# A change to a kernel

A Trainium2 kernel in Tile. Each change is traced through the code before it is run; then its result is given, and at the end why.

## The inputs

From the reference program:

~~~python
D_MODEL = 2048
BATCH = 1
SEQ = 128
DEPTH = 1
DEC_BATCH = 1
DEC_SEQ = 512
PAST_LEN = 128
GRID_W = 64
N_HEADS = 8
QK_NOPE_DIM = 128
ROPE_DIM = 64
V_DIM = 128
KV_RANK = 256
ATTN_W = N_HEADS * V_DIM
CONV_W = D_MODEL - ATTN_W
CONV_K = 3
Q_COLS = N_HEADS * (QK_NOPE_DIM + ROPE_DIM)
IN_COLS = Q_COLS + KV_RANK + ROPE_DIM + 3 * CONV_W
D_FF = -(-8 * D_MODEL // (3 * 256)) * 256
Q_BLOCK = 128
ROPE_THETA = 10000.0
EPS = 1e-6
kernel_name = "hybrid_mla_shortconv_diffusion_step"
_drawn_inputs = setup_inputs
def setup_inputs(seed: int = 0) -> dict:
    key = jax.random.key(seed)
    ks = jax.random.split(key, 24)
    f32 = jnp.float32
    def nrm(k, shape, s=1.0):
        return jax.random.normal(k, shape, f32) * s
    def gain(k, shape):
        return 1.0 + 0.05 * jax.random.normal(k, shape, f32)
    return {
        'x_prompt': nrm(ks[0], (BATCH, SEQ, D_MODEL)),
        'x_sample': nrm(ks[1], (DEC_BATCH, DEC_SEQ, D_MODEL)),
        'cache_ckv': nrm(ks[2], (DEC_BATCH, DEPTH, PAST_LEN, KV_RANK)),
        'cache_krope': nrm(ks[3], (DEC_BATCH, DEPTH, PAST_LEN, ROPE_DIM)),
        'c': nrm(ks[4], (DEC_BATCH, D_MODEL)),
        'c_ctx': nrm(ks[5], (D_MODEL,)),
        'w_ada': nrm(ks[6], (DEPTH, D_MODEL, 6 * D_MODEL), 0.5 * D_MODEL ** -0.5),
        'b_ada': nrm(ks[7], (DEPTH, 6 * D_MODEL), 0.02),
        'g_norm1': gain(ks[8], (DEPTH, D_MODEL)),
        'w_in': nrm(ks[9], (DEPTH, D_MODEL, IN_COLS), D_MODEL ** -0.5),
        'g_kv': gain(ks[10], (DEPTH, KV_RANK)),
        'w_uk': nrm(ks[11], (DEPTH, KV_RANK, N_HEADS, QK_NOPE_DIM), KV_RANK ** -0.5),
        'w_uv': nrm(ks[12], (DEPTH, KV_RANK, N_HEADS, V_DIM), KV_RANK ** -0.5),
        'w_conv': nrm(ks[13], (DEPTH, CONV_K, CONV_W), CONV_K ** -0.5),
        'g_attn_out': gain(ks[14], (DEPTH, ATTN_W)),
        'g_conv_out': gain(ks[15], (DEPTH, CONV_W)),
        'w_out': nrm(ks[16], (DEPTH, D_MODEL, D_MODEL), D_MODEL ** -0.5),
        'g_norm2': gain(ks[17], (DEPTH, D_MODEL)),
        'w_gate_up': nrm(ks[18], (DEPTH, D_MODEL, 2 * D_FF), D_MODEL ** -0.5),
        'w_down': nrm(ks[19], (DEPTH, D_FF, D_MODEL), D_FF ** -0.5),
        'g_final': gain(ks[20], (D_MODEL,)),
    }
def setup_inputs(seed=0):
    import zlib
    import numpy as np
    out = dict(_drawn_inputs(seed))
    spreads = {}
    factors = {'cache_krope': 3.351, 'g_attn_out': 5.654, 'g_conv_out': 5.62, 'g_norm2': 4.099}
    for name, (base, spread) in spreads.items():
        noise = np.random.default_rng([zlib.crc32(name.encode()), seed]).standard_normal(out[name].shape)
        drawn = base * np.exp(spread * noise) if base else spread * noise
        out[name] = __import__('jax').numpy.asarray(drawn.astype(out[name].dtype))
    for name, factor in factors.items():
        out[name] = (out[name] * factor).astype(out[name].dtype)
    return out
~~~

## The kernel

This version passes the check below. Lines that stand in the diff are not repeated here, as marked.

~~~python
from contextlib import ExitStack
import numpy as np
import concourse.bacc as bacc
import concourse.bass as bass
import concourse.tile as tile
from concourse import mybir
from concourse.bass_utils import run_bass_kernel_spmd
F32 = mybir.dt.float32
F32R = mybir.dt.float32r
AF = mybir.ActivationFunctionType
ALU = mybir.AluOpType
AX = mybir.AxisListType
P = 128
D = 2048
KT = D // P
NH = 8
NOPE = 128
ROPE = 64
KVR = 256
CW = 1024
DFF = 5632
NMID = DFF // P
CHUNK = 4
NCH = NMID // CHUNK
S = 512
C = 128
QK = NOPE + ROPE
# ... lines 28 to 40 stand in the diff
def build(nc, a):
    with tile.TileContext(nc) as tc, ExitStack() as es:
        pool = es.enter_context(tc.tile_pool(name="sb", bufs=1))
# ... lines 44 to 56 stand in the diff
        return psum.tile([P, 512], F32, name="psB", tag="psB", bufs=2)
    def sam(t):
# ... lines 59 to 81 stand in the diff
        if len(dims) == 2:
            ap = ap.rearrange("p (a b) -> p a b", a=dims[0])
        return ap
# ... lines 85 to 109 stand in the diff
        V.tensor_tensor(tt, oo, oo, op=ALU.mult)
# ... lines 111 to 160 stand in the diff
            T.transpose(pb[:, 256 + v * P:256 + (v + 1) * P], ev[:, v * P:(v + 1) * P], ident)
        col = pb[:, 256:512].rearrange("p (v j x) -> p j v x", v=2, j=4)[:, :, :, 0]
# ... lines 163 to 218 stand in the diff
        for q in range(4):
            i, o_ = 32 * q, 32 * (q ^ 1)
            V.tensor_tensor(t[o_:o_ + 32], sam(p)[i:i + 32], sin[i:i + 32], op=ALU.mult)
        V.tensor_tensor(sam(o), sam(o), t, op=ALU.add)
        A.copy(pro(o), pro(p))
        return o
    ckv_h, ckv_l = [R(F32R, (P, 640)) for _ in range(2)], [R(F32R, (P, 640)) for _ in range(2)]
    ckvp = pool.tile([P, 2, C], F32, name="ckvp")
    ssq = R()
    add_sq(ssq, part[0], True)
    add_sq(ssq, part[1], False)
    rk = rstd(ssq, KVR)
    ctx = cst("ctx", 2, P)
    for i in range(2):
        n = R()
        V.scalar_tensor_tensor(n, part[i], cst("gkv")[:, i:i + 1], rk, op0=ALU.mult, op1=ALU.mult)
        split(ckv_h[i][:, 0:128], ckv_l[i][:, 0:128], ctx[:, i, :])
        split(two(ckv_h[i][:, 128:640], 256), two(ckv_l[i][:, 128:640], 256), sam(n))
        A.copy(two(ckvp[:, i, :], 64), pro(n))
    nc.scalar.dma_start(a["o_ckv"], ckvp)
    kr_h, kr_l = R(F32R, (P, 640)), R(F32R, (P, 640))
    ko = rope(part[2])
    split(kr_h[:, 0:128], kr_l[:, 0:128], cst("ctxkr"))
# ... lines 242 to 309 stand in the diff
            pb = psB()
            pv = pb.rearrange("p (t e d) -> p t e d", t=2, e=2)
            for t in range(t0, t0 + n):
# ... lines 313 to 321 stand in the diff
        for r in range(2):
            T.matmul(pb[:, 0:256], ckvp[:, r, :], raw[:, 1, r, :], start=r == 0, stop=r == 1)
        vp = small([P, 256], "vp")
# ... lines 325 to 487 stand in the diff
    col = np.tile(np.arange(GRID_W, dtype=np.float32), rows)
    nf = ROPE // 4
    inv = np.float32(10000.0) ** (-np.arange(nf, dtype=np.float32) / np.float32(nf))
    ang = np.concatenate([row[:, None] * inv, col[:, None] * inv], axis=-1).astype(np.float32)
    cos, sin = np.cos(ang).T, np.sin(ang).T
    return np.ascontiguousarray(np.stack([np.concatenate([cos] * 4), np.concatenate([sin, -sin] * 2)])
                                .reshape(2, P, 2, 256).astype(np.float32))
def _arrays(i):
    i = {k: np.asarray(v) for k, v in i.items()}
    d = {}
    xs, xp = i["x_sample"][0], i["x_prompt"][0]
    x = np.concatenate([xs[:256], xp[:64], xs[256:], xp[64:]])
    d["x"] = np.ascontiguousarray(x.T.reshape(KT, P, 2, 320))
    dup = lambda v: np.repeat(_feat(v)[:, :, None], 2, axis=2).reshape(P, -1)
# ... lines 502 to 530 stand in the diff
    d["w_out"] = _cols(np.concatenate([wo[CW:], wo[:CW]]), KT)
    gu = i["w_gate_up"][0].reshape(D, 2, NMID, P).transpose(0, 2, 1, 3).reshape(D, -1)
    d["w_gu"] = _cols(gu, 2 * NMID)
# ... lines 534 to 540 stand in the diff
    aps = {n: nc.dram_tensor(n, v.shape, F32, kind="ExternalInput").ap() for n, v in arrays.items()}
    for n, s in _OUTS.items():
# ... lines 543 to 549 stand in the diff
    kr = np.ascontiguousarray(res["o_kr"].T)[None, None]
    return yp, ys, ckv, kr
~~~

## The check

Each version is built for the chip and then run in the instruction-level simulator with its race detector on. The run must end, and the outputs must be finite and agree with the reference within bounds. A version can fail by a data race, a semaphore race, a deadlock, NaN or inf, wrong values, a read of memory that it has not written, or a refusal by the build. The simulator fills memory that was never written with NaN and refuses most reads of bytes that still belong to an earlier tile. Tile gives a tile its slot at its first write; tiles of one tag take their slots in the order in which the code first writes them, while other ready work may be reordered; a deadlock over slots is found when the kernel is built.

## Change 1, to the kernel above

~~~diff
--- before.py
+++ after.py
@@ -28,13 +28,18 @@
 SCALE = QK ** -0.5
 EPS = 1e-6
 GRID_W = 64
-NR = 61
-NEARLY = 8
+NR = 66
+NFILL = 6
+NW = 4
+ADA_LOW = 400
+FILL_LOW = 600
+NEARLY = 10
+GROUPS = [[0]] + [[k, k + 1] for k in range(1, 15, 2)] + [[15]]
 _OFF = {}
 _n = 0
-for _name, _w in (("cc", 2 * KT), ("bada", 2 * 96), ("g1", 2 * KT), ("g2", 2 * KT), ("gkv", 2),
+for _name, _w in (("bada", 2 * 96), ("g1", 2 * KT), ("g2", 2 * KT), ("gkv", 2),
                   ("gattn", 8), ("gconv", 8), ("gfin", KT), ("wconv", 24), ("ident", P),
-                  ("ctx", 2 * P), ("ctxkr", P)):
+                  ("ctx", 2 * P), ("ctxkr", P), ("sel", 4)):
     _OFF[_name] = (_n, _n + _w)
     _n += _w
 NCONST = _n
@@ -44,13 +49,17 @@
         psum = es.enter_context(tc.tile_pool(name="ps", bufs=1, space=bass.MemoryType.PSUM))
         _emit(nc, tc, pool, psum, a)
 def _emit(nc, tc, pool, psum, a):
-    V, A, T = nc.vector, nc.scalar, nc.tensor
+    V, A, T, G = nc.vector, nc.scalar, nc.tensor, nc.gpsimd
     def R(dtype=F32, shape=(P, 2, 320), name="r"):
         return pool.tile(list(shape), dtype, name=name, tag="R", bufs=NR)
     def Wt(kind, shape, dtype):
-        return pool.tile(list(shape), dtype, name=kind, tag=kind, bufs=3)
+        return pool.tile(list(shape), dtype, name=kind, tag=kind, bufs=3 if kind == "wr" else NW)
     def small(shape, name, bufs=2, dtype=F32):
         return pool.tile(list(shape), dtype, name=name, tag=name, bufs=bufs)
+    def aw():
+        return pool.tile([P, 512], F32, name="aw", tag="aw", bufs=5)
+    def xin():
+        return pool.tile([P, 2, 320], F32, name="xin", tag="xin", bufs=3)
     def psA():
         return psum.tile([P, 2, 512], F32, name="psA", tag="psA", bufs=3)
     def psB():
@@ -59,23 +68,33 @@
         return t[:, :, 0:256]
     def pro(t):
         return t[:, :, 256:320]
+    def row(t):
+        return t[:, :, 0:320]
     def two(ap, n):
         return ap.rearrange("p (j n) -> p j n", j=2)
+    PARTS = ((0, sam), (1, pro))
     def split(hi, lo, src):
         A.copy(hi, src)
         V.tensor_tensor(lo, src, hi.bitcast(F32), op=ALU.subtract)
-    def load_split(src, shape):
+    def split_mul(hi, lo, src, s):
+        A.mul(hi, src, s)
+        V.scalar_tensor_tensor(lo, src, s, hi.bitcast(F32), op0=ALU.mult, op1=ALU.subtract)
+    def load(src, shape):
         raw = Wt("wr", shape, F32)
         nc.sync.dma_start(raw, src)
+        return raw
+    def wsplit(raw):
+        shape = raw.shape
         hi, lo = Wt("wh", shape, F32R), Wt("wl", shape, F32R)
         split(hi, lo, raw)
         return hi, lo
-    def mm3(out, wh, wl, xh, xl, first, last):
-        for i, (w, x) in enumerate(((wh, xh), (wh, xl), (wl, xh))):
-            for j in range(2):
-                T.matmul(out[:, j, 0:320], w, x[:, j, :], start=first and i == 0, stop=last and i == 2)
+    def mm3(out, w, x, first, last, n=320, halves=(0, 1)):
+        for i, (p, q) in enumerate(((0, 0), (0, 1), (1, 0))):
+            for j in halves:
+                T.matmul(out[:, j, 0:n], w[p], x[q][:, j, 0:n], start=first and i == 0, stop=last and i == 2)
+    cc = pool.tile([P, KT, 2], F32, name="cc")
+    nc.sync.dma_start(cc, a["cc"])
     const = pool.tile([P, NCONST], F32, name="const")
-    nc.sync.dma_start(const, a["const"])
     def cst(name, *dims):
         lo, hi = _OFF[name]
         ap = const[:, lo:hi]
@@ -85,25 +104,24 @@
     ident = cst("ident")
     bada = cst("bada", 96, 2)
     ones = pool.tile([P, P], F32, name="ones")
-    nc.gpsimd.memset(ones, 1.0)
+    G.memset(ones, 1.0)
     eps = pool.tile([P, 1], F32, name="eps")
-    nc.gpsimd.memset(eps, EPS)
+    G.memset(eps, EPS)
     sc = pool.tile([P, KT, 2], F32, name="sc")
-    A.activation(sc, cst("cc", KT, 2), AF.Silu)
     scp = R(F32, (P, KT, 32))
-    nc.gpsimd.memset(scp, 0.0)
+    G.memset(scp, 0.0)
+    A.activation(sc, cc, AF.Silu)
     A.copy(scp[:, :, 0:2], sc)
-    mod1 = pool.tile([P, 2, KT, 2], F32, name="mod1")
+    mod1 = pool.tile([P, KT, 2, 2], F32, name="mod1")
     mod2 = pool.tile([P, 64, 2], F32, name="mod2")
-    def rstd(ssq, width, out=None, sl=slice(0, 320)):
+    def rstd(ssq, width, halves=(0, 1), out=None):
         out = out or R()
-        n = sl.stop - sl.start
+        hs = slice(halves[0], halves[-1] + 1)
         ps = psA()
-        pv = ps[:, :, 0:n]
-        for j in range(2):
-            T.matmul(ps[:, j, 0:n], ones, ssq[:, j, sl], start=True, stop=True)
+        for j in halves:
+            T.matmul(ps[:, j, 0:320], ones, ssq[:, j, :], start=True, stop=True)
         v, t = R(), R()
-        vv, tt, oo = v[:, :, 0:n], t[:, :, 0:n], out[:, :, sl]
+        pv, vv, tt, oo = ps[:, hs, 0:320], v[:, hs, :], t[:, hs, :], out[:, hs, :]
         A.activation(tt, pv, AF.Ln, bias=eps, scale=1.0 / width)
         V.tensor_scalar(vv, pv, 1.0 / width, EPS, op0=ALU.mult, op1=ALU.add)
         A.activation(oo, tt, AF.Exp, scale=-0.5)
@@ -111,50 +129,47 @@
         V.scalar_tensor_tensor(tt, tt, -0.5, vv, op0=ALU.mult, op1=ALU.mult)
         V.scalar_tensor_tensor(oo, tt, 1.5, oo, op0=ALU.add, op1=ALU.mult)
         return out
-    def add_sq(acc, t, first):
+    def add_sq(acc, t, first, e=G):
         if first:
             A.activation(acc, t, AF.Square)
         else:
             q = R()
-            A.activation(q, t, AF.Square)
-            V.tensor_tensor(acc, acc, q, op=ALU.add)
+            qv = q if len(t.shape) == 3 else q[:, 0, :]
+            A.activation(qv, t, AF.Square)
+            e.tensor_tensor(acc, acc, qv, op=ALU.add)
     def ada1(g):
         pb = psB()
         for q in range(8):
-            w = pool.tile([P, 2, 512], F32, name="ada", tag="ada", bufs=3)
+            w = aw()
             nc.sync.dma_start(w, a["ada1"][g, q])
-            for kk in range(2):
-                k = 2 * q + kk
-                for j in range(4):
-                    T.matmul(pb[32 * j:32 * j + 32, 0:P], scp[:, k, :], w[:, kk, j * P:(j + 1) * P],
-                             start=k == 0, stop=k == KT - 1)
+            w = two(w, 256)
+            for j in range(4):
+                kk = j // 2
+                T.matmul(pb[32 * j:32 * j + 32, 0:P], scp[:, 2 * q + kk, :], w[:, kk, (j % 2) * P:(j % 2 + 1) * P],
+                         start=q == 0, stop=q == 7)
+        if g == 0:
+            nc.sync.dma_start(const, a["const"])
         ev = small([P, 256], "ev")
         A.copy(ev[:, 0:P], pb[:, 0:P])
-        T.transpose(pb[:, 256:384], ev[:, 0:P], ident)
-        col = pb[:, 256:384].rearrange("p (j x) -> p j x", x=32)[:, :, 0:2]
-        ks = slice(2 * g, 2 * g + 2)
-        V.tensor_tensor(mod1[:, 0, ks, :], col[:, 0:2, :], bada[:, ks, :], op=ALU.add)
-        t = small([P, 2, 2], "t22")
-        V.tensor_tensor(t, col[:, 2:4, :], bada[:, KT + 2 * g:KT + 2 * g + 2, :], op=ALU.add)
-        V.tensor_scalar(t, t, 1.0, None, op0=ALU.add)
-        V.tensor_tensor(mod1[:, 1, ks, :], t, cst("g1", KT, 2)[:, ks, :], op=ALU.mult)
+        T.matmul(pb[:, 256:260], ev[:, 0:P], cst("sel"), start=True, stop=True)
+        b = const[:, _OFF["bada"][0]:_OFF["bada"][0] + 64].rearrange("p (s k v) -> p k s v", s=2, v=2)[:, g]
+        V.tensor_tensor(mod1[:, g], two(pb[:, 256:260], 2), b, op=ALU.add)
+        V.scalar_tensor_tensor(mod1[:, g, 1], mod1[:, g, 1], 1.0, cst("g1", KT, 2)[:, g, :], op0=ALU.add, op1=ALU.mult)
     def ada2(b):
-        acc = pool.tile([P, 2, 512], F32, name="acc", tag="acc", bufs=1)
-        for q in range(8):
-            w = pool.tile([P, 2, 512], F32, name="ada", tag="ada", bufs=3)
-            nc.sync.dma_start(w, a["ada2"][b, q])
-            for kk in range(2):
-                k = 2 * q + kk
-                for v in range(2):
-                    if k == 0:
-                        V.tensor_scalar(acc[:, v, :], w[:, kk, :], sc[:, k, v:v + 1], None, op0=ALU.mult)
-                    else:
-                        V.scalar_tensor_tensor(acc[:, v, :], w[:, kk, :], sc[:, k, v:v + 1], acc[:, v, :],
-                                               op0=ALU.mult, op1=ALU.add)
+        acc = [R(F32, (P, 512)) for _ in range(2)]
+        for k in range(KT):
+            w = aw()
+            nc.sync.dma_start(w, a["ada2"][b, k])
+            for v in range(2):
+                if k == 0:
+                    V.tensor_scalar(acc[v], w, sc[:, k, v:v + 1], None, op0=ALU.mult)
+                else:
+                    V.scalar_tensor_tensor(acc[v], w, sc[:, k, v:v + 1], acc[v], op0=ALU.mult, op1=ALU.add)
         pb = psB()
-        for j in range(4):
-            T.matmul(pb[32 * j:32 * j + 32, 0:256], ones[:, 0:32], acc[:, :, j * P:(j + 1) * P],
-                     start=True, stop=True)
+        for v in range(2):
+            for j in range(4):
+                T.matmul(pb[32 * j:32 * j + 32, v * P:(v + 1) * P], ones[:, 0:32], acc[v][:, j * P:(j + 1) * P],
+                         start=True, stop=True)
         ev = small([P, 256], "ev")
         A.copy(ev, pb[:, 0:256])
         for v in range(2):
@@ -163,56 +178,72 @@
         fs = slice(4 * b, 4 * b + 4)
         V.tensor_tensor(mod2[:, fs, :], col, bada[:, 32 + 4 * b:36 + 4 * b, :], op=ALU.add)
         if 8 <= b < 12:
-            V.tensor_scalar(mod2[:, fs, :], mod2[:, fs, :], 1.0, None, op0=ALU.add)
             g = cst("g2", KT, 2)[:, 4 * (b - 8):4 * (b - 8) + 4, :]
-            V.tensor_tensor(mod2[:, fs, :], mod2[:, fs, :], g, op=ALU.mult)
+            V.scalar_tensor_tensor(mod2[:, fs, :], mod2[:, fs, :], 1.0, g, op0=ALU.add, op1=ALU.mult)
     todo2 = list(range(16))
     def ada2_some(n, upto=16):
         for _ in range(n):
             if todo2 and todo2[0] < upto:
-                ada2(todo2.pop(0))
+                with tc.high_priority(offset=-ADA_LOW):
+                    ada2(todo2.pop(0))
+    def modulate(xk, sh, sc_, hl=None):
+        hi, lo = hl or (R(F32R, (P, 2, 322)), R(F32R, (P, 2, 322)))
+        for v, f in PARTS:
+            split_mul(f(hi), f(lo), f(xk), sc_[:, v:v + 1])
+        split(hi[:, :, 320:322], lo[:, :, 320:322], sh.unsqueeze(2).broadcast_to([P, 2, 2]))
+        return hi, lo
+    def scaled(ps, r):
+        t, c2 = R(), small([P, 2], "c2", 4)
+        V.tensor_tensor(t, row(ps), r, op=ALU.mult)
+        V.tensor_copy(c2, ps[:, :, 320])
+        return t, c2
+    def finish(ps, r):
+        t, c2 = scaled(ps, r)
+        o = R()
+        for v, f in PARTS:
+            A.activation(f(o), f(t), AF.Identity, bias=c2[:, v:v + 1])
+        return o
+    hs = []
+    part = [None] * NEARLY
+    ssq = R()
     ada1(0)
-    xt = []
-    ssq = R()
-    for k in range(KT):
-        t = R()
-        nc.sync.dma_start(t, a["x"][k])
-        xt.append(t)
-        add_sq(ssq, t, k == 0)
+    xq = list(range(KT))
+    def load_x(n):
+        for _ in range(n):
+            if xq:
+                k = xq.pop(0)
+                t = xin()
+                nc.sync.dma_start(t, a["x"][k])
+                xt[k] = t
+                add_sq(ssq, t, k == 0)
+    xt = {}
+    load_x(1)
+    for gi, ks in enumerate(GROUPS):
+        ws = {}
+        for k in ks:
+            if k not in xt:
+                load_x(1)
+            hs.append(modulate(xt.pop(k), mod1[:, k, 0], mod1[:, k, 1]))
+            for i in range(2):
+                raw = load(a["w_early"][k, i], (P, 5, P))
+                ws[k, i] = R(F32R, (P, 5, P)), R(F32R, (P, 5, P))
+                split(*ws[k, i], raw)
+            if k + 1 < KT:
+                ada1(k + 1)
+        for m in range(NEARLY):
+            ps = psA()
+            for k in ks:
+                mm3(ps, [t[:, m % 5, :] for t in ws[k, m // 5]], hs[k], k == ks[0], k == ks[-1], 322)
+            if gi == 0:
+                part[m] = R(F32, (P, 2, 322))
+                V.tensor_copy(part[m], ps[:, :, 0:322])
+            else:
+                V.tensor_tensor(part[m], ps[:, :, 0:322], part[m], op=ALU.add)
     r1 = rstd(ssq, D)
-    def modulate(xk, r, sh, sc_):
-        xr, h = R(), R()
-        V.tensor_tensor(xr, xk, r, op=ALU.mult)
-        hi, lo = R(F32R), R(F32R)
-        for v, f in ((0, sam), (1, pro)):
-            A.activation(f(h), f(xr), AF.Identity, bias=sh[:, v:v + 1], scale=sc_[:, v:v + 1])
-        split(hi, lo, h)
-        return hi, lo
     cos, sin = R(F32, (P, 2, 256)), R(F32, (P, 2, 256))
-    hh, hl = [], []
-    part = [None] * NEARLY
-    for g in range(8):
-        if g + 1 < 8:
-            ada1(g + 1)
-        if g == 6:
-            nc.sync.dma_start(cos, a["rope"][0])
-            nc.sync.dma_start(sin, a["rope"][1])
-        for k in (2 * g, 2 * g + 1):
-            hi, lo = modulate(xt[k], r1, mod1[:, 0, k, :], mod1[:, 1, k, :])
-            hh.append(hi)
-            hl.append(lo)
-        ws = [load_split(a["w_early"][g, i], (P, 2, 4, P)) for i in range(2)]
-        for m in range(NEARLY):
-            wh, wl = ws[m // 4]
-            ps = psA()
-            for kk in range(2):
-                mm3(ps, wh[:, kk, m % 4, :], wl[:, kk, m % 4, :], hh[2 * g + kk], hl[2 * g + kk],
-                    kk == 0, kk == 1)
-            if g == 0:
-                part[m] = R()
-                V.tensor_copy(part[m], ps[:, :, 0:320])
-            else:
-                V.tensor_tensor(part[m], ps[:, :, 0:320], part[m], op=ALU.add)
+    nc.sync.dma_start(cos, a["rope"][0])
+    nc.sync.dma_start(sin, a["rope"][1])
+    part = [finish(p, r1) for p in part]
     def rope(p):
         o, t = R(), R(F32, (P, 2, 256))
         V.tensor_tensor(sam(o), sam(p), cos, op=ALU.mult)
@@ -242,68 +273,65 @@
     split(two(kr_h[:, 128:640], 256), two(kr_l[:, 128:640], 256), sam(ko))
     krp = [pool.tile([P, C], F32, name=f"krp{i}") for i in range(2)]
     for i in range(2):
-        nc.gpsimd.memset(krp[i], 0.0)
+        G.memset(krp[i], 0.0)
         A.copy(two(krp[i][64 * i:64 * i + 64, :], 64), pro(ko)[64 * i:64 * i + 64])
     nc.scalar.dma_start(a["o_kr"], krp[0][0:64, :])
     qr = [rope(part[3 + i]) for i in range(4)]
-    qn = [part[7]]
-    def proj(name, idx, xh, xl, ps):
-        for i in range(2):
-            wh, wl = load_split(a[name][idx, i], (P, 8, P))
+    qn = part[7:]
+    del part, cos, sin, ko
+    def proj(w, xs, pieces=(0, 1), n=320):
+        ps = psA()
+        for i in pieces:
+            raw = load(w[i], (P, 8, P))
             for kk in range(8):
-                k = 8 * i + kk
-                mm3(ps, wh[:, kk, :], wl[:, kk, :], xh[k], xl[k], k == 0, k == KT - 1)
-        return ps[:, :, 0:320]
+                if kk % 4 == 0:
+                    ws = wsplit(raw[:, kk:kk + 4, :])
+                mm3(ps, [t[:, kk % 4, :] for t in ws], xs[8 * i + kk], i == pieces[0] and kk == 0,
+                    i == pieces[-1] and kk == 7, n)
+        return ps
     wcv = cst("wconv", 8, 3)
     conv = []
     cssq = R()
     for c in range(8):
-        u = R()
-        A.copy(u, proj("w_rest", 3 * c, hh, hl, psA()))
-        pg = proj("w_rest", 3 * c + 1, hh, hl, psA())
+        u = finish(proj(a["w_rest"][3 * c], hs, n=322), r1)
+        t, c2 = scaled(proj(a["w_rest"][3 * c + 1], hs, n=322), r1)
         z, y = R(F32, (P, 640)), R(F32, (P, 640))
-        V.tensor_tensor(two(z[:, 0:S], 256), sam(pg), sam(u), op=ALU.mult)
-        V.tensor_tensor(two(z[:, S:640], 64), pro(pg), pro(u), op=ALU.mult)
+        for v, f, zz in ((0, sam, two(z[:, 0:S], 256)), (1, pro, two(z[:, S:640], 64))):
+            V.scalar_tensor_tensor(zz, f(t), c2[:, v:v + 1], f(u), op0=ALU.add, op1=ALU.mult)
         A.mul(y, z, wcv[:, c, 1:2])
         for lo, hi in ((0, S), (S, 640)):
             V.scalar_tensor_tensor(y[:, lo + 1:hi], z[:, lo:hi - 1], wcv[:, c, 0:1], y[:, lo + 1:hi],
                                    op0=ALU.mult, op1=ALU.add)
             V.scalar_tensor_tensor(y[:, lo:hi - 1], z[:, lo + 1:hi], wcv[:, c, 2:3], y[:, lo:hi - 1],
                                    op0=ALU.mult, op1=ALU.add)
-        pb_ = proj("w_rest", 3 * c + 2, hh, hl, psA())
+        t, c2 = scaled(proj(a["w_rest"][3 * c + 2], hs, n=322), r1)
         o = R()
-        V.tensor_tensor(sam(o), sam(pb_), two(y[:, 0:S], 256), op=ALU.mult)
-        V.tensor_tensor(pro(o), pro(pb_), two(y[:, S:640], 64), op=ALU.mult)
+        for v, f, yy in ((0, sam, two(y[:, 0:S], 256)), (1, pro, two(y[:, S:640], 64))):
+            V.scalar_tensor_tensor(f(o), f(t), c2[:, v:v + 1], yy, op0=ALU.add, op1=ALU.mult)
         conv.append(o)
         add_sq(cssq, o, c == 0)
         ada2_some(1)
-    for h in range(1, NH):
-        t = R()
-        A.copy(t, proj("w_rest", 23 + h, hh, hl, psA()))
-        qn.append(t)
+    for h in range(len(qn), NH):
+        qn.append(finish(proj(a["w_rest"][24 + h - (NEARLY - 7)], hs, n=322), r1))
         if h % 3 == 0:
             ada2_some(1)
-    del hh, hl
+    del hs
     def kv_pair(pr):
-        raw = Wt("wr", (P, 2, 2, 256), F32)
-        nc.sync.dma_start(raw, a["w_kv"][pr])
-        hi, lo = Wt("wh", (P, 2, 2, 256), F32R), Wt("wl", (P, 2, 2, 256), F32R)
-        split(hi, lo, raw)
-        res = []
-        for e in range(2):
+        raw = load(a["w_kv"][pr], (P, 2, 2, 256))
+        uk, uv = wsplit(raw[:, 0]), wsplit(raw[:, 1])
+        def keys(e):
             cs = slice(e * P, (e + 1) * P)
             ps = psA()
             for r in range(2):
-                mm3(ps, hi[:, 0, r, cs], lo[:, 0, r, cs], two(ckv_h[r], 320), two(ckv_l[r], 320),
-                    r == 0, r == 1)
+                mm3(ps, [t[:, r, cs] for t in uk], (two(ckv_h[r], 320), two(ckv_l[r], 320)), r == 0, r == 1)
             kh, kl = R(F32R), R(F32R)
-            split(kh, kl, ps[:, :, 0:320])
+            split(kh, kl, row(ps))
             pb = psB()
             for r in range(2):
                 T.matmul(pb[:, 0:C], raw[:, 0, r, cs], ckvp[:, r, :], start=r == 0, stop=r == 1)
-            kp = small([P, C], "kp", 4)
+            kp = small([P, C], "kp")
             A.copy(kp, pb[:, 0:C])
-            res.append([kh, kl, kp])
+            return kh, kl, kp
         vh, vl = [R(F32R, (P, 5, P)) for _ in range(2)], [R(F32R, (P, 5, P)) for _ in range(2)]
         for t0 in (0, 2, 4):
             n = min(2, 5 - t0)
@@ -313,9 +341,9 @@
                 out = pb[:, (t - t0) * 256:(t - t0 + 1) * 256]
                 ts = slice(t * P, (t + 1) * P)
                 for r in range(2):
-                    T.matmul(out, ckv_h[r][:, ts], hi[:, 1, r, :], start=r == 0, stop=False)
-                    T.matmul(out, ckv_h[r][:, ts], lo[:, 1, r, :], start=False, stop=False)
-                    T.matmul(out, ckv_l[r][:, ts], hi[:, 1, r, :], start=False, stop=r == 1)
+                    T.matmul(out, ckv_h[r][:, ts], uv[0][:, r, :], start=r == 0, stop=False)
+                    T.matmul(out, ckv_h[r][:, ts], uv[1][:, r, :], start=False, stop=False)
+                    T.matmul(out, ckv_l[r][:, ts], uv[0][:, r, :], start=False, stop=r == 1)
             for e in range(2):
                 split(vh[e][:, t0:t0 + n, :], vl[e][:, t0:t0 + n, :], pv[:, 0:n, e, :])
         pb = psB()
@@ -325,163 +353,226 @@
         A.copy(vp, pb[:, 0:256])
         qp = small([P, C], "qrp")
         A.mul(two(qp, 64), pro(qr[pr]), SCALE)
-        for e in range(2):
-            res[e] += [vh[e], vl[e], vp[:, e * P:(e + 1) * P], qp]
-        return res
+        return keys, [(vh[e], vl[e], vp[:, e * P:(e + 1) * P]) for e in range(2)], qp
     def q_split(h):
         pr, e = h // 2, h % 2
         qh, ql, qs = R(F32R, (P, S)), R(F32R, (P, S)), R(F32R, (P, S))
-        src = sam(qn[h])
-        A.activation(two(qh, 256), src, AF.Copy, scale=SCALE)
-        V.scalar_tensor_tensor(two(ql, 256), src, SCALE, two(qh, 256).bitcast(F32), op0=ALU.mult, op1=ALU.subtract)
+        split_mul(two(qh, 256), two(ql, 256), sam(qn[h]), SCALE)
         a0, b0 = 64 * e, 64 * (1 - e)
-        src = sam(qr[pr])[a0:a0 + 64]
-        hi = two(qs[a0:a0 + 64, :], 256)
-        A.activation(hi, src, AF.Copy, scale=SCALE)
-        V.scalar_tensor_tensor(two(qs[b0:b0 + 64, :], 256), src, SCALE, hi.bitcast(F32), op0=ALU.mult, op1=ALU.subtract)
+        split_mul(two(qs[a0:a0 + 64, :], 256), two(qs[b0:b0 + 64, :], 256), sam(qr[pr])[a0:a0 + 64], SCALE)
         qp = small([P, C], "qnp")
         A.mul(two(qp, 64), pro(qn[h]), SCALE)
         return qh, ql, qs, qp
-    def softmax(s, pr_, n):
+    anchor = [None, None]
+    def softmax(s, p):
         nm, sm = small([P, 1], "nm", 4), small([P, 1], "sm", 4)
-        if n == 640:
-            V.tensor_reduce(nm, s, axis=AX.XY, op=ALU.max, negate=True)
-        else:
-            V.tensor_reduce(nm, s, axis=AX.X, op=ALU.max, negate=True)
-        A.activation(pr_, s, AF.Exp, bias=nm, accum_out=sm)
+        anchor[1] = V.tensor_reduce(nm, s, axis=AX.XY if len(s.shape) == 3 else AX.X, op=ALU.max, negate=True)
+        anchor[0] = A.activation(p, s, AF.Exp, bias=nm, accum_out=sm)
         V.reciprocal(sm, sm)
-        V.tensor_scalar(pr_, pr_, sm, None, op0=ALU.mult)
+        A.mul(p, p, sm)
     attn = []
     assq = R()
-    def scores(h, kv, q):
-        kh, kl, kp, vh, vl, vp, qrp = kv
+    def scores(h, k, q, qrp, j):
+        kh, kl, kp = k
         qh, ql, qs, qnp = q
         out = []
-        for t in range(4):
+        for t in (2 * j, 2 * j + 1):
             ts = slice(t * P, (t + 1) * P)
             ps = psA()
             for i, (st, mv) in enumerate(((qh, kh), (qh, kl), (ql, kh), (qs, two(kr_h, 320)), (qs, two(kr_l, 320)))):
-                for j in range(2):
-                    T.matmul(ps[:, j, 0:320], st[:, ts], mv[:, j, :], start=i == 0, stop=i == 4)
+                for i2 in range(2):
+                    T.matmul(ps[:, i2, 0:320], st[:, ts], mv[:, i2, :], start=i == 0, stop=i == 4)
             p = R()
-            softmax(ps[:, :, 0:320], p, 640)
+            softmax(row(ps), p)
+            out.append(p.rearrange("p a b -> p (a b)"))
+        if j:
+            pb = psB()
+            T.matmul(pb[:, 0:C], qnp, kp, start=True, stop=False)
+            T.matmul(pb[:, 0:C], qrp, krp[h % 2], start=False, stop=True)
+            p = small([P, C], "pp")
+            softmax(pb[:, 0:C], p)
             out.append(p)
-        pb = psB()
-        T.matmul(pb[:, 0:C], qnp, kp, start=True, stop=False)
-        T.matmul(pb[:, 0:C], qrp, krp[h % 2], start=False, stop=True)
-        p = small([P, C], "pp")
-        softmax(pb[:, 0:C], p, C)
-        out.append(p)
         return out
-    def values(h, kv, pr_):
-        kh, kl, kp, vh, vl, vp, qrp = kv
-        o = R()
+    def values(h, v, j, p):
+        vh, vl, vp = v
+        if j == 0:
+            attn.append(R())
+        o = attn[h]
         po = psA()
-        for kt in range(5):
+        for k0 in (0, 2, 4):
+            n = min(2, 5 - k0)
             pb = psB()
-            for t in range(4):
-                T.transpose(pb[:, t * P:(t + 1) * P], pr_[t].rearrange("p a b -> p (a b)")[:, kt * P:(kt + 1) * P], ident)
-            ph, pl = R(F32R, (P, S)), R(F32R, (P, S))
-            split(ph, pl, pb)
-            for i, (st, mv) in enumerate(((vh, ph), (vh, pl), (vl, ph))):
-                T.matmul(po[:, 0, :], st[:, kt, :], mv, start=kt == 0 and i == 0, stop=kt == 4 and i == 2)
-        pb = psB()
-        T.transpose(pb[:, 0:C], pr_[4], ident)
-        pt = small([P, C], "pt")
-        A.copy(pt, pb[:, 0:C])
-        T.matmul(po[:, 1, 0:C], vp, pt, start=True, stop=True)
-        A.copy(sam(o), two(po[:, 0, :], 256))
-        A.copy(pro(o), two(po[:, 1, 0:C], 64))
-        attn.append(o)
-        add_sq(assq, o, h == 0)
-    kvs = {}
-    kvs[0] = kv_pair(0)
+            for k in range(n):
+                for t in range(2):
+                    T.transpose(pb[:, k * 256 + t * P:k * 256 + (t + 1) * P], p[t][:, (k0 + k) * P:(k0 + k + 1) * P], ident)
+            ph, pl = R(F32R, (P, 2, 256)), R(F32R, (P, 2, 256))
+            split(ph[:, 0:n, :], pl[:, 0:n, :], two(pb, 256)[:, 0:n, :])
+            for k in range(n):
+                for i, (st, mv) in enumerate(((vh, ph), (vh, pl), (vl, ph))):
+                    T.matmul(po[:, 0, 0:256], st[:, k0 + k, :], mv[:, k, :], start=k0 + k == 0 and i == 0,
+                             stop=k0 + k == 4 and i == 2)
+        A.copy(o[:, j, 0:256], po[:, 0, 0:256])
+        if j:
+            pb = psB()
+            T.transpose(pb[:, 0:C], p[2], ident)
+            pt = small([P, C], "pt")
+            A.copy(pt, pb[:, 0:C])
+            T.matmul(po[:, 1, 0:C], vp, pt, start=True, stop=True)
+            A.copy(pro(o), two(po[:, 1, 0:C], 64))
+            add_sq(assq, o, h == 0)
+    def gains(ts, g):
+        res = []
+        for i, t in enumerate(ts):
+            hl = R(F32R), R(F32R)
+            split_mul(*hl, t, g[:, i:i + 1])
+            res.append(hl)
+        return res
+    rc = rstd(cssq, CW)
+    ns = gains(conv, cst("gconv"))
+    del conv
+    x1 = []
+    def add_gated(ps, r, m, base):
+        t = R()
+        V.tensor_tensor(t, row(ps), r, op=ALU.mult)
+        for v, f in PARTS:
+            V.scalar_tensor_tensor(f(x1[m]), f(t), mod2[:, m, v:v + 1], f(base), op0=ALU.mult, op1=ALU.add)
+    def out_conv(m):
+        xk = xin()
+        nc.sync.dma_start(xk, a["x"][m])
+        ps = proj(a["w_out"][m], ns, (0,))
+        x1.append(R())
+        add_gated(ps, rc, m, xk)
     prev = None
+    kv = kv_pair(0)
+    k, q = kv[0](0), q_split(0)
     for h in range(NH):
-        q = q_split(h)
-        pr_ = scores(h, kvs[h // 2][h % 2], q)
-        if h % 2 == 0 and h // 2 + 1 < NH // 2:
-            kvs[h // 2 + 1] = kv_pair(h // 2 + 1)
-        if prev is not None:
-            values(*prev)
-        prev = (h, kvs[h // 2][h % 2], pr_)
-        if h % 3 == 2:
-            ada2_some(1)
+        for j in range(2):
+            p = scores(h, k, q, kv[2], j)
+            v = kv[1][h % 2]
+            if j and h + 1 < NH:
+                with tc.issue_after(anchor[0].ins), tc.issue_after(anchor[1].ins):
+                    if h % 2:
+                        kv = kv_pair(h // 2 + 1)
+                    k, q = kv[0]((h + 1) % 2), q_split(h + 1)
+            if prev is not None:
+                values(*prev)
+            prev = (h, v, j, p)
+        with tc.high_priority(offset=-FILL_LOW):
+            if len(x1) < NFILL:
+                out_conv(len(x1))
     values(*prev)
-    nh, nl = [], []
-    for ts, gname, sq in ((conv, "gconv", cssq), (attn, "gattn", assq)):
-        r = rstd(sq, CW)
-        for i in range(8):
-            n, hi, lo = R(), R(F32R), R(F32R)
-            V.scalar_tensor_tensor(n, ts[i], cst(gname)[:, i:i + 1], r, op0=ALU.mult, op1=ALU.mult)
-            split(hi, lo, n)
-            nh.append(hi)
-            nl.append(lo)
-    ada2_some(4, 4)
-    x1 = []
+    ns += gains(attn, cst("gattn"))
+    del attn
+    ada2_some(16, 12)
+    ra = rstd(assq, CW)
     ssq = R()
+    hs = []
     for m in range(KT):
-        xk = R()
-        nc.sync.dma_start(xk, a["x"][m])
-        ps = proj("w_out", m, nh, nl, psA())
-        o = R()
-        for v, f in ((0, sam), (1, pro)):
-            V.scalar_tensor_tensor(f(o), f(ps), mod2[:, m, v:v + 1], f(xk), op0=ALU.mult, op1=ALU.add)
-        x1.append(o)
-        add_sq(ssq, o, m == 0)
-        if m % 3 == 2:
-            ada2_some(1)
-    del nh, nl, conv, attn
-    ada2_some(16, 12)
+        if m >= len(x1):
+            out_conv(m)
+        add_gated(proj(a["w_out"][m], ns, (1,)), ra, m, x1[m])
+        add_sq(ssq, x1[m], m == 0)
+        hs.append(modulate(x1[m], mod2[:, 16 + m, :], mod2[:, 32 + m, :]))
+    del ns
     r2 = rstd(ssq, D)
-    hh, hl = [], []
+    def gate(ps, r=None):
+        s = R()
+        if r is None:
+            A.activation(s, row(ps), AF.Silu)
+        else:
+            t, c2 = scaled(ps, r)
+            for v, f in PARTS:
+                A.activation(f(s), f(t), AF.Silu, bias=c2[:, v:v + 1])
+        return s
+    def up(s, ps, r=None):
+        if r is None:
+            V.tensor_tensor(s, row(ps), s, op=ALU.mult)
+        else:
+            t, c2 = scaled(ps, r)
+            for v, f in PARTS:
+                V.scalar_tensor_tensor(f(s), f(t), c2[:, v:v + 1], f(s), op0=ALU.add, op1=ALU.mult)
+        hl = R(F32R), R(F32R)
+        split(*hl, s)
+        return hl
+    ps3 = [psA() for _ in range(3)]
+    for i in range(2):
+        raw = [load(a["w_gu"][m, i], (P, 8, P)) for m in range(3)]
+        for kk in range(8):
+            k = 8 * i + kk
+            if kk % 4 == 0:
+                ws = [wsplit(t[:, kk:kk + 4, :]) for t in raw]
+            for m in range(3):
+                mm3(ps3[m], [w[:, kk % 4, :] for w in ws[m]], hs[k], k == 0, k == KT - 1, 322)
     for k in range(KT):
-        hi, lo = modulate(x1[k], r2, mod2[:, 16 + k, :], mod2[:, 32 + k, :])
-        hh.append(hi)
-        hl.append(lo)
+        xr, h = R(), R()
+        V.tensor_tensor(xr, x1[k], r2, op=ALU.mult)
+        for v, f in PARTS:
+            A.activation(f(h), f(xr), AF.Identity, bias=mod2[:, 16 + k, v:v + 1], scale=mod2[:, 32 + k, v:v + 1])
+        split(row(hs[k][0]), row(hs[k][1]), h)
+    mids = [up(gate(ps3[0], r2), ps3[1], r2)]
+    s1 = gate(ps3[2], r2)
+    del ps3
     def mid(m):
-        pg = proj("w_gu", 2 * m, hh, hl, psA())
-        s = R()
-        A.activation(s, pg, AF.Silu)
-        pu = proj("w_gu", 2 * m + 1, hh, hl, psA())
-        V.tensor_tensor(s, pu, s, op=ALU.mult)
-        hi, lo = R(F32R), R(F32R)
-        split(hi, lo, s)
-        return hi, lo
-    fssq = R()
-    def down(c, mids):
-        for mp in range(8):
-            wh, wl = load_split(a["w_down"][c, mp], (P, 2, CHUNK, P))
+        s = s1 if m == 1 else gate(proj(a["w_gu"][2 * m], hs))
+        return up(s, proj(a["w_gu"][2 * m + 1], hs))
+    def add_down(ps, m, js):
+        for v, cs in ((0, slice(0, 256)), (1, slice(256, 320))):
+            V.scalar_tensor_tensor(x1[m][:, js, cs], ps[:, js, cs], mod2[:, 48 + m, v:v + 1], x1[m][:, js, cs],
+                                   op0=ALU.mult, op1=ALU.add)
+    def down(c, mids, mps):
+        for mp in mps:
+            raw = load(a["w_down"][c, mp], (P, 2, CHUNK, P))
             for e in range(2):
-                m = 2 * mp + e
                 ps = psA()
+                ws = wsplit(raw[:, e])
                 for kk in range(CHUNK):
-                    mm3(ps, wh[:, e, kk, :], wl[:, e, kk, :], mids[kk][0], mids[kk][1], kk == 0, kk == CHUNK - 1)
-                pv = ps[:, :, 0:320]
-                for v, f in ((0, sam), (1, pro)):
-                    V.scalar_tensor_tensor(f(x1[m]), f(pv), mod2[:, 48 + m, v:v + 1], f(x1[m]),
-                                           op0=ALU.mult, op1=ALU.add)
-                if c == NCH - 1:
-                    add_sq(fssq, x1[m], m == 0)
-    prev = None
+                    mm3(ps, [t[:, kk, :] for t in ws], mids[kk], kk == 0, kk == CHUNK - 1)
+                add_down(ps, 2 * mp + e, slice(0, 2))
     for c in range(NCH):
-        mids = [mid(CHUNK * c)]
-        ada2_some(4)
-        if prev is not None:
-            down(c - 1, prev)
+        last = c == NCH - 1
+        if c > 0:
+            mids = [mid(CHUNK * c)]
+            down(c - 1, prev, range(4 if last else 8))
+        else:
+            ada2_some(16)
         mids += [mid(CHUNK * c + i) for i in range(1, CHUNK)]
+        if last:
+            down(c - 1, prev, range(4, 8))
         prev = mids
-    del hh, hl
-    down(NCH - 1, prev)
-    rf = rstd(fssq, D)
+    ws = []
+    for mp in range(8):
+        raw = load(a["w_down"][NCH - 1, mp], (P, 2, CHUNK, P))
+        for e in range(2):
+            hl = [t.rearrange("p a b -> p (a b)")[:, 0:512].rearrange("p (k m) -> p k m", m=P) for t in hs[2 * mp + e]]
+            split(*hl, raw[:, e])
+            ws.append(hl)
+    fssq, rf = R(), R()
+    def out_y(m, j):
+        o = R(F32, (P, 320))
+        V.scalar_tensor_tensor(o, x1[m][:, j, :], cst("gfin")[:, m:m + 1], rf[:, j, :], op0=ALU.mult, op1=ALU.mult)
+        nc.sync.dma_start(a["o_y"][m, j], o)
+    for j in range(2):
+        for m in range(KT):
+            ps = psA()
+            for kk in range(CHUNK):
+                mm3(ps, [w[:, kk, :] for w in ws[m]], mids[kk], kk == 0, kk == CHUNK - 1, halves=(j,))
+            add_down(ps, m, slice(j, j + 1))
+            add_sq(fssq[:, j, :], x1[m][:, j, :], m == 0, V)
+            if j:
+                out_y(m, 0)
+        rstd(fssq, D, (j,), rf)
     for m in range(KT):
-        o = R()
-        V.scalar_tensor_tensor(o, x1[m], cst("gfin")[:, m:m + 1], rf, op0=ALU.mult, op1=ALU.mult)
-        nc.sync.dma_start(a["o_y"][m], o)
+        out_y(m, 1)
 def _cols(w, m):
     return np.ascontiguousarray(w.reshape(2, 8, P, m, P).transpose(3, 0, 2, 1, 4))
 def _feat(v):
     return v.reshape(-1, P).T
+def _select():
+    s = np.zeros((P, 4), np.float32)
+    for j in range(4):
+        for v in range(2):
+            s[32 * j + v, 2 * (j % 2) + v] = 1.0
+    return s
 def _tables():
     rows = S // GRID_W
     row = np.repeat(np.arange(rows, dtype=np.float32), GRID_W)
@@ -502,29 +593,30 @@
     ctxT = i["cache_ckv"][0, 0].T
     krT = i["cache_krope"][0, 0].T
     d["const"] = np.ascontiguousarray(np.concatenate([
-        np.stack([_feat(i["c"][0]), _feat(i["c_ctx"])], axis=2).reshape(P, -1),
         dup(i["b_ada"][0]), dup(i["g_norm1"][0]), dup(i["g_norm2"][0]),
         _feat(i["g_kv"][0]), _feat(i["g_attn_out"][0]), _feat(i["g_conv_out"][0]), _feat(i["g_final"]),
         i["w_conv"][0].T.reshape(8, P, 3).transpose(1, 0, 2).reshape(P, -1),
         np.eye(P, dtype=np.float32),
         ctxT.reshape(2, P, P).transpose(1, 0, 2).reshape(P, -1),
         np.concatenate([krT, krT]),
+        _select(),
     ], axis=1))
+    d["cc"] = np.ascontiguousarray(np.stack([_feat(i["c"][0]), _feat(i["c_ctx"])], axis=2))
     wa = i["w_ada"][0]
-    sh, scl = wa[:, :D].reshape(8, 2, P, 8, 256), wa[:, D:2 * D].reshape(8, 2, P, 8, 256)
-    d["ada1"] = np.ascontiguousarray(np.concatenate([sh, scl], axis=4).transpose(3, 0, 2, 1, 4))
-    d["ada2"] = np.ascontiguousarray(wa[:, 2 * D:].reshape(8, 2, P, 16, 512).transpose(3, 0, 2, 1, 4))
+    d["ada1"] = np.ascontiguousarray(wa[:, :2 * D].reshape(8, 2, P, 2, KT, P).transpose(4, 0, 2, 1, 3, 5)
+                                     .reshape(KT, 8, P, 2, 256))
+    d["ada2"] = np.ascontiguousarray(wa[:, 2 * D:].reshape(KT, P, 16, 512).transpose(2, 0, 1, 3))
     w = i["w_in"][0]
     o1 = NH * QK
     o2 = o1 + KVR
     o3 = o2 + ROPE
     heads = w[:, :o1].reshape(D, NH, QK)
     kr = w[:, o2:o3]
-    early = np.concatenate([w[:, o1:o2], kr, kr, heads[:, :, NOPE:].reshape(D, -1), heads[:, 0, :NOPE]], axis=1)
-    d["w_early"] = np.ascontiguousarray(early.reshape(8, 2, P, 2, 4, P).transpose(0, 3, 2, 1, 4, 5))
+    early = np.concatenate([w[:, o1:o2], kr, kr, heads[:, :, NOPE:].reshape(D, -1), heads[:, :NEARLY - 7, :NOPE].reshape(D, -1)], axis=1)
+    d["w_early"] = np.ascontiguousarray(early.reshape(KT, P, 2, 5, P).transpose(0, 2, 1, 3, 4))
     bg, cg, u = (w[:, o3 + n * CW:o3 + (n + 1) * CW].reshape(D, 8, P) for n in range(3))
     trip = np.stack([u, cg, bg], axis=2).reshape(D, -1)
-    d["w_rest"] = _cols(np.concatenate([trip, heads[:, 1:, :NOPE].reshape(D, -1)], axis=1), 31)
+    d["w_rest"] = _cols(np.concatenate([trip, heads[:, NEARLY - 7:, :NOPE].reshape(D, -1)], axis=1), 39 - NEARLY)
     uk, uv = i["w_uk"][0].reshape(2, P, 4, 256), i["w_uv"][0].reshape(2, P, 4, 256)
     d["w_kv"] = np.ascontiguousarray(np.stack([uk, uv]).transpose(3, 2, 0, 1, 4))
     wo = i["w_out"][0]
@@ -534,7 +626,7 @@
     d["w_down"] = np.ascontiguousarray(i["w_down"][0].reshape(NCH, CHUNK, P, 8, 2, P).transpose(0, 3, 2, 4, 1, 5))
     d["rope"] = _tables()
     return d
-_OUTS = {"o_y": (KT, P, 2, 320), "o_ckv": (P, 2, C), "o_kr": (ROPE, C)}
+_OUTS = {"o_y": (KT, 2, P, 320), "o_ckv": (P, 2, C), "o_kr": (ROPE, C)}
 def kernel(**inputs):
     arrays = _arrays(inputs)
     nc = bacc.Bacc("TRN2", target_bir_lowering=False, num_devices=1, dynamic_dma_scratch_size=1024)
@@ -543,7 +635,7 @@
         aps[n] = nc.dram_tensor(n, s, F32, kind="ExternalOutput").ap()
     build(nc, aps)
     res = run_bass_kernel_spmd(nc, [arrays], core_ids=[0]).results[0]
-    y = res["o_y"].reshape(D, 2, 320)
+    y = res["o_y"].transpose(0, 2, 1, 3).reshape(D, 2, 320)
     ys = np.ascontiguousarray(y[:, :, :256].reshape(D, S).T)[None]
     yp = np.ascontiguousarray(y[:, :, 256:].reshape(D, C).T)[None]
     ckv = np.ascontiguousarray(res["o_ckv"].transpose(2, 1, 0).reshape(C, KVR))[None, None]
~~~

### Trace

1. The diff in order.
- Constants: `NR` 61→66, `NFILL`, `NW = 4`, `NEARLY` 8→10, `GROUPS`; `cc` leaves the const table and `sel` (4 columns) joins it.
- Pools: `Wt` has 3 bufs for `wr` and 4 for `wh`/`wl`; new tags `aw` (5 × [P,512]) and `xin` (3 × [P,2,320]). Tags `ada`, `acc` and `t22` go.
- Helpers: `split_mul`, `load`, `wsplit`, and `mm3` with width and halves.
- `mod1` is reshaped to [P,KT,2,2]; `rstd` takes halves; `add_sq` adds on GpSimd by default.
- `ada1` handles one k and uses a `sel` matmul; `ada2` accumulates in two R tiles.
- `modulate` makes (P,2,322) R tiles; `scaled`/`finish` add tag `c2` (4 bufs).
- The early loop runs over `GROUPS`; `proj` splits weights four k-tiles at a time.
- Attention runs in half heads with `issue_after`; `kp` goes from 4 bufs to 2.
- `w_out` runs in two parts; the first three FFN products start before `r2`; the last `down` reuses the `hs` tiles.
- Host layouts and `o_y` change.

2. `ada1`: 8 trips, each loading (P,2,256). j=0,1 use kk=0 and j=2,3 use kk=1, each in its own quadrant of `pb`, with start at q=0 and stop at q=7. `_select` puts 1 at row 32j+v, column 2(j%2)+v, so the product sums the two k halves into shift and scale. Does its `start=True` disturb the earlier groups of that bank? They are complete, and `A.copy(ev[:, 0:P], pb[:, 0:P])` feeds the new matmul, so the old partials are no longer needed. `ev` is fully written in 0:P only if rows 2..31 of each quadrant are written; `scp` is 32 wide and memset, so they are.

3. `const` is now loaded inside `ada1(0)`. The first const reader is `cst("sel")`, after that DMA in code; `cc` has its own DMA before the Silu. Written before read.

4. The shift columns. `split(hi[:, :, 320:322], ...)` writes `sh[:, j]` into both columns of half j. `ps[:, :, 320]` then gives [P,2], one value per modulation vector. For half j, `c2[:, j]` is W·sh_j, and `finish` adds `c2[:, v]` to the sample or prompt columns after multiplying by r. W·(x·s)·r + W·sh equals the old result. 322 columns fit the 512 of a bank.

5. GpSimd adds: `e.tensor_tensor(acc, acc, qv, ...)` works on R tiles in SBUF. No PSUM operand reaches GpSimd.

6. PSUM: `psA` is 2 banks × 3 and `psB` 1 bank × 2, 8 banks in all, unchanged. `ps3` holds all three psA slots until `up` and `gate`, and nothing between them takes another psA after `rstd(ssq, D)`, whose own psA is first written earlier in the code. No cycle there.

7. R slots in the FFN: `hs` 32 and `x1` 16 make 48. For the last c, `prev` 8 and four mids 8 make 64, plus `s` 65. That fits 66, so the raised `NR` has a purpose and a slot deadlock is not forced there. Early loop: 32 + 10 parts + 8 weights + `ssq` and `scp` = 52, with room for temporaries.

8. Does the pool still fit? A tag reserves its bufs, each sized to the largest tile of the tag. The largest R tile is now (P,2,322): 2·322·4 = 2576 bytes, where 2560 was the maximum. Bytes per partition, with no padding:
- R: 66 × 2576 = 170016.
- `wr`: (P,8,P) is 4096; × 3 = 12288.
- `wh`, `wl`: `raw[:, kk:kk+4, :]`, `raw[:, 0]` of kv and `raw[:, e]` are all 2048; 2 × 4 × 2048 = 16384.
- `aw`: 5 × 2048 = 10240.
- `xin`: 3 × 2560 = 7680.
Subtotal 216608.

9. Single tiles: const is 192+32+32+2+8+8+16+24+128+256+128+4 = 830 floats = 3320; `cc` 128; `ones` 512; `eps` 4; `sc` 128; `mod1` 256; `mod2` 512; `ckvp` 1024; `krp` 1024. Sum 6908. Small tags: `ev` 2048, `c2` 32, `kp` 1024, `vp` 2048, `qrp` 1024, `qnp` 1024, `nm` 16, `sm` 16, `pp` 1024, `pt` 1024. Sum 9280. Total 216608 + 6908 + 9280 = 232796 bytes.

10. The limit: the Trainium skill's SBUF page gives 224 KiB active per partition, 229376 bytes, before any descriptor scratch. `dynamic_dma_scratch_size=1024` suggests 1024 bytes of scratch here, leaving 228352. The total is 3420 over even the full 229376; padding can only add.

11. Does the same count agree with the passing version? R 61 × 2560 = 156160; `wr`/`wh`/`wl` 9 × 4096 = 36864; `ada` 12288; `acc` 4096; singles about 6.9 KB (const 858 floats = 3432, no `cc`); small tags 10.3 to 10.6 KB with `kp` at 4 bufs. About 226.9 KB with slots padded to 32 bytes, which is under 228352 by roughly 1.4 KB. So the counting reproduces a passing version just below the limit. It also shows that the usual 16 KiB scratch is not reserved, since that version would not fit in 208 KiB.

12. The difference: R +13856, `xin` +7680, against `wh`/`wl` −8192, `ada`→`aw` −2048, `acc` −4096, and `kp`/`t22`/`c2` about −1 KB. Net about +6.2 KB on a margin of 1.4 KB. Could one tag be overestimated? Every shape is printed: `load(w[i], (P, 8, P))` fixes `wr`, and `hl or (R(F32R, (P, 2, 322)), ...)` fixes R. All these tags belong to the single `sb` pool, open for the whole kernel, so none can take over another's space.

13. Remaining places. The last `down` writes (P,512) views of `hs` after the mids have been issued on those tiles, an ordinary write after read that Tile tracks. `o_y` as (KT,2,P,320) with `transpose(0, 2, 1, 3)` restores feature order. `w_rest` has 39−10 = 29 blocks, and index 24+h−3 runs from 24 to 28 for h=3..7. These are consistent.

14. Weighing: the arithmetic of the algorithm, the slot counts traced and the PSUM use hold up. The SBUF reservation exceeds the physical partition on any schedule, and it is met at build time before anything runs. The forecast is a refusal for lack of space.

Verdict before the run: the build refuses it (chance of passing: 9 in 100).

### Result

The version was refused by the build.

~~~text
ValueError: Not enough space for pool "sb" with 228.71875 kb per partition, max_allocated=0 in MemoryType.SB. There was 222.8740234375 kb per partition left
  Pool allocated at kernel.py:48
  line 636, in kernel: build(nc, aps)
  line 47, in build: with tile.TileContext(nc) as tc, ExitStack() as es:
~~~

## Trying a fix

Steps 8 to 12 found it: "sb" asks 228.71875 kb with 222.8740234375 kb left, 5985 bytes over. `aw` and `xin` need one live tile each, so both can shrink. Step 14 missed a second fault: `ns`, `x1` and growing `hs` overrun 66 R; hoisting `out_conv` frees 16.

~~~diff
--- before.py
+++ after.py
@@ -58,7 +58,7 @@
         return pool.tile(list(shape), dtype, name=name, tag=name, bufs=bufs)
     def aw():
-        return pool.tile([P, 512], F32, name="aw", tag="aw", bufs=5)
+        return pool.tile([P, 512], F32, name="aw", tag="aw", bufs=3)
     def xin():
-        return pool.tile([P, 2, 320], F32, name="xin", tag="xin", bufs=3)
+        return pool.tile([P, 2, 320], F32, name="xin", tag="xin", bufs=2)
     def psA():
         return psum.tile([P, 2, 512], F32, name="psA", tag="psA", bufs=3)
@@ -468,7 +468,7 @@
     ssq = R()
     hs = []
+    for m in range(len(x1), KT):
+        out_conv(m)
     for m in range(KT):
-        if m >= len(x1):
-            out_conv(m)
         add_gated(proj(a["w_out"][m], ns, (1,)), ra, m, x1[m])
         add_sq(ssq, x1[m], m == 0)
~~~

Two `aw` slots and one `xin` slot give back 4096 + 2560 = 6656 bytes, leaving 671 spare. With the conv products done first, the `w_out` loop peaks at m = 14: 16 `ns`, 16 `x1`, 30 `hs`, `ra` and `ssq`, 64 of 66 R slots. The last FFN chunk needs 65. What remains is a fault the build had not reached, such as an operand rule or a further slot count; the traced arithmetic looks right. Chance of passing: 77 in 100.

The patched version passed the check.

The patched version passed; it was not run on a chip. The run confirms that the pool now fits, and the patch cures that fault. The `out_conv` hoist was not tried alone, so the R shortage rests on counting. Given up are two `aw` slots, one `xin` slot and the interleaving of the late conv products with the attention products; `NR = 65` would have saved another 2592 bytes.

## Why change 1 failed

An SBUF pool reserves, while it is open (here for the whole kernel), each tag's `bufs` times its largest tile, rounded up to 32 bytes; with that rounding the printed shapes give the message's total exactly. Before the change the R tiles were 2560 bytes, 61 of them, and there was no `xin`; its other tiles took 15296 bytes more than now, and in all the kernel took 226912 bytes and fitted. The change adds 14912 bytes for R and 7680 for `xin`, which is 7296 more than it gives back.

On a chip. The build refuses this version, so no program exists and nothing reaches a chip.

On a chip. The build refuses this version, so no program exists and nothing reaches a chip.

The trace in hindsight. Steps 8 to 12 decided it, by the right cause.
- Step 9, "232796 bytes": padded, 234208. The missing 1412 are R 1056, `nm` and `sm` 224, `c2` 96, `eps` 28 and const 8. Step 8 left padding out openly.
- Step 10, "leaving 228352": the message gives 228223. Taking the scratch size from `dynamic_dma_scratch_size` was a guess.
- Step 12, "Net about +6.2 KB on a margin of 1.4 KB": 7296 bytes on 1311.

Step 7 left out the `w_out` loop. At m=10, `ns` holds 32 R tiles, `x1` 10, `hs` 20, `rc`, `ra` and `ssq` 3, and the `t` of `add_gated` 1: all 66. The next tile, `x1[10]`, waits on `ns`, whose conv half `out_conv(15)` still reads. A slot deadlock looks likely behind the refusal. No run showed it, since the patched version mends both at once.

To carry over. When a change adds a tag or a tile, raises a tag's `bufs` or widens its largest tile, even by two columns, sum `bufs` times the 32-byte-padded largest tile over every tag of the SBUF pool against the space left.
